# A change to a kernel

A Trainium2 kernel in raw Bass. Each change is traced through the code before it is run; then its result is given, and at the end why.

## The inputs

From the reference program:

~~~python
D_MODEL = 1024
BATCH = 1
SEQ = 2048
DEPTH = 1
N_META = 16
EXPAND = 2
D_MIX = EXPAND * D_MODEL
POOL_WINDOWS = (2, 4, 8, 16)
N_POOL_GROUPS = len(POOL_WINDOWS)
D_POOL = D_MIX // 4
POOL_GROUP = D_POOL // N_POOL_GROUPS
MAX_WINDOW = max(POOL_WINDOWS)
D_SSM = D_MIX - D_POOL
SSM_HEAD_DIM = 64
N_SSM_HEADS = D_SSM // SSM_HEAD_DIM
N_SSM_GROUPS = 4
HEADS_PER_GROUP = N_SSM_HEADS // N_SSM_GROUPS
D_STATE = 128
CONV_WIDTH = 4
CHUNK = 128
D_XBC = D_SSM + 2 * N_SSM_GROUPS * D_STATE
D_IN_PROJ = D_POOL + D_SSM + D_XBC + N_SSM_HEADS
META_PAD = (-N_META) % CHUNK
D_FF = 4 * D_MODEL
EPS = 1e-5
kernel_name = "hymba_pool_ssd_hybrid"
_drawn_inputs = setup_inputs
def setup_inputs(seed: int = 0) -> dict:
    key = jax.random.key(seed)
    ks = jax.random.split(key, 20)
    f32 = jnp.float32
    nrm = lambda k, shape, s: jax.random.normal(k, shape, f32) * s
    dt0 = jnp.exp(jax.random.uniform(ks[8], (DEPTH, N_SSM_HEADS), f32, np.log(1e-3), np.log(1e-1)))
    return {
        "x": nrm(ks[0], (BATCH, SEQ, D_MODEL), 1.0),
        "meta": nrm(ks[1], (N_META, D_MODEL), 1.0),
        "norm_mix_w": 1.0 + nrm(ks[2], (DEPTH, D_MODEL), 0.05),
        "w_in": nrm(ks[3], (DEPTH, D_MODEL, D_IN_PROJ), D_MODEL ** -0.5),
        "pool_w": nrm(ks[4], (DEPTH, N_POOL_GROUPS, POOL_GROUP, POOL_GROUP), POOL_GROUP ** -0.5),
        "pool_scale": 1.0 + nrm(ks[5], (DEPTH, D_POOL), 0.1),
        "conv_w": nrm(ks[6], (DEPTH, CONV_WIDTH, D_XBC), CONV_WIDTH ** -0.5),
        "conv_b": nrm(ks[7], (DEPTH, D_XBC), 0.02),
        "dt_bias": dt0 + jnp.log(-jnp.expm1(-dt0)),
        "a_log": jnp.log(jax.random.uniform(ks[9], (DEPTH, N_SSM_HEADS), f32, 1.0, 16.0)),
        "d_skip": 1.0 + nrm(ks[10], (DEPTH, N_SSM_HEADS), 0.1),
        "ssm_norm_w": 1.0 + nrm(ks[11], (DEPTH, D_SSM), 0.05),
        "w_out": nrm(ks[12], (DEPTH, D_MIX, D_MODEL), D_MIX ** -0.5),
        "norm_ffn_w": 1.0 + nrm(ks[13], (DEPTH, D_MODEL), 0.05),
        "w_ff1": nrm(ks[14], (DEPTH, D_MODEL, D_FF), D_MODEL ** -0.5),
        "w_ff2": nrm(ks[15], (DEPTH, D_FF, D_MODEL), D_FF ** -0.5),
        "norm_f_w": 1.0 + nrm(ks[16], (D_MODEL,), 0.05),
    }
def setup_inputs(seed=0):
    import zlib
    import numpy as np
    out = dict(_drawn_inputs(seed))
    spreads = {}
    factors = {'meta': 2.752, 'conv_b': 2.846}
    for name, (base, spread) in spreads.items():
        noise = np.random.default_rng([zlib.crc32(name.encode()), seed]).standard_normal(out[name].shape)
        drawn = base * np.exp(spread * noise) if base else spread * noise
        out[name] = __import__('jax').numpy.asarray(drawn.astype(out[name].dtype))
    for name, factor in factors.items():
        out[name] = (out[name] * factor).astype(out[name].dtype)
    return out
~~~

## The kernel

This version passes the check below. Parts that the changes do not touch are left out, as marked.

~~~python
from contextlib import ExitStack
import concourse.bass as bass
from concourse import mybir
P = 128
D_MODEL, SEQ, N_META = 1024, 2048, 16
D_POOL, D_SSM, HEAD = 512, 1536, 64
GROUPS, HEADS_PER_GROUP = 4, 6
HEADS = GROUPS * HEADS_PER_GROUP
GW = HEADS_PER_GROUP * HEAD
D_FF = 4096
EPS = 1e-5
FAR = -1e30
# ... lines 13 to 18 left out
CH = TB // P
KT = D_MODEL // P
CONV_TILES = (D_SSM + 2 * GROUPS * P) // P
STEPS = GROUPS * CH
UNITS_G = 8
U_POOL = GROUPS * UNITS_G
U_OUT = U_POOL + D_POOL // P
UNITS = U_OUT + 16
RING = 4
# ... lines 28 to 53 left out
class Signal:
    def __init__(self, sem, per_block, start=1, first=None):
        self.sem, self.per_block, self.start = sem, per_block, start
        self.first = per_block if first is None else first
    def wait(self, eng, b, n):
        assert self.start + n >= 1
        done = self.first + (b - 1) * self.per_block if b else 0
        eng.wait_ge(self.sem, done + (self.start + n))
class Steps:
    def __init__(self, eng, sem):
        self.eng, self.sem, self.n = eng, sem, 0
    def mark(self, ins):
        self.n += 1
        ins.then_inc(self.sem, 1)
        return self.n
    def wait(self, n):
        self.eng.wait_ge(self.sem, n)
    def link(self, ins):
        self.wait(self.mark(ins))
# ... lines 73 to 93 left out
    return sum(conv_tile(m) is not None for m in range(unit_of(b, v) + 1))
# ... lines 95 to 106 left out
def build(nc, x, meta, norm_mix_w, w_in, pool_w, pool_scale, conv_w, conv_b, dt_bias, a_log,
          d_skip, ssm_norm_w, w_out, norm_ffn_w, w_ff1, w_ff2, norm_f_w, out):
    ctx = ExitStack()
    with ctx:
# ... lines 111 to 131 left out
        raw = sb("raw", [P, RING, 1024])
        w_at = nc.sbuf_base
        w_both = sb("w_both", [P, 2, 2, 1024], F32R)
        w_hi, w_lo = w_both[:, :, 0, :], w_both[:, :, 1, :]
# ... lines 136 to 144 left out
        xw = sb("xw", [P, GW])
# ... lines 146 to 149 left out
        S = sb("S", [P, GROUPS, GW])
        hist = sb("hist", [P, CONV_TILES, 3])
        phist = sb("phist", [P, 4, 16])
        tri = sb("tri", [P, P])
# ... lines 154 to 183 left out
        s_both = at("s_both", [P, 2, GW], h_at, F32R)
        xw_both = at("xw_both", [P, 2, GW], h_at + 3072, F32R)
# ... lines 186 to 217 left out
        bank = [ctx.enter_context(nc.psum_tensor(f"bank{i}", [P, 512], F32)) for i in range(4)]
# ... lines 219 to 233 left out
        raw_ready = [sem(f"raw_ready{i}") for i in range(RING)]
        w_hi_ready = sem("w_hi_ready")
        w_lo_ready = sem("w_lo_ready")
        w_stored = [sem(f"w_stored{i}") for i in range(2)]
        w_loaded = [sem(f"w_loaded{i}") for i in range(RING)]
# ... lines 239 to 274 left out
        zc_ps = sig("zc_ps", STEPS)
        xb_ready = sig("xb_ready", STEPS)
        exp_ready = sig("exp_ready", STEPS)
        zs_ready = sig("zs_ready", STEPS)
        xw_ready = sig("xw_ready", STEPS)
        g_ready = sig("g_ready", STEPS)
        cs_split_hi = sig("cs_split_hi", 2 * STEPS, 1, 0)
        s_split_lo = sig("s_split_lo", STEPS, 1, 0)
        xw_split_hi = sig("xw_split_hi", STEPS, 1, 0)
# ... lines 284 to 290 left out
        state_ready = sig("state_ready", STEPS)
# ... lines 292 to 359 left out
        def softplus_rest(steps, rows, n, chunks, part=None):
# ... lines 361 to 372 left out
            steps.link(nc.vector.scalar_tensor_tensor(nv[R, N], nv[R, N], 1.0, s_[R, N],
                                                      ALU.add, ALU.mult))
            steps.link(nc.vector.tensor_scalar(v[R, N], v[R, N], 0.0, None, ALU.max))
            steps.link(nc.vector.scalar_tensor_tensor(dtt[R, N], nv[R, N], 2.0, v[R, N],
                                                      ALU.mult, ALU.add))
            three = "p (c h) -> p c h"
            return nc.vector.scalar_tensor_tensor(
                dA[R, N].rearrange(three, h=HEADS), dtt[R, N].rearrange(three, h=HEADS), -1.0,
                expa[R, :].unsqueeze(1).to_broadcast([rows, chunks, HEADS]), ALU.mult, ALU.mult)
        def put(sp, N, src):
            sp.dma_start(raw[:, N % RING, :].rearrange("p (k c) -> p k c", c=src.shape[2]),
                         src).then_inc(raw_ready[N % RING], 16)
# ... lines 385 to 387 left out
        def unit_weights(N):
            if N < UNITS:
                return w_hi[:, N % 2, :], w_lo[:, N % 2, :]
            j = (N - UNITS) % RING
            return w_ring[:, j, 0, :], w_ring[:, j, 1, :]
        def weights_ready(pe, N):
            if N < UNITS:
                pe.wait_ge(w_lo_ready, N + 1)
            else:
                pe.wait_ge(w_loaded[(N - UNITS) % RING], 32 * ((N - UNITS) // RING + 1))
        PW_SCALED = 7
        PW_TURNED = 10
        FOLDED = [U_OUT + d * 8 + u for d in range(2) for u in range(8) if OUT_ORDER[u] < 2]
        def out_rows(N):
            return 2 * OUT_ORDER[(N - U_OUT) % 8]
        def raw_half(N, kk):
            return raw[:, N % RING, kk * 512:(kk + 1) * 512]
        def scale_rows(act, N):
            if N in FOLDED:
                f = FOLDED.index(N)
                for kk in range(2):
                    act.wait_ge(c_pe, PW_TURNED + 2 * f + kk + 1)
                    last = nc.scalar.activation(raw_half(N, kk), bank[kk][:, :], ACT.Copy)
            else:
                for kk in range(2):
                    w = W_NSSM + out_rows(N) + kk - 4
                    last = nc.scalar.activation(raw_half(N, kk), raw_half(N, kk), ACT.Copy,
                                                scale=par[:, w:w + 1])
            last.then_inc(c_act, 1)
            act.wait_ge(c_act, PW_SCALED + N - U_OUT + 1)
        def high_part(act, N):
            if N >= UNITS:
                return
            act.wait_ge(raw_ready[N % RING], 16 * (N // RING + 1 + (N % RING == 0)))
            if N >= U_OUT:
                scale_rows(act, N)
            if N >= 2:
                act.wait_ge(unit_done.sem, N - 1)
# ... lines 426 to 436 stand in the diff
        x_junk = pre[:, :, :].rearrange("p s t -> p (s t)")[:, 0:D_MODEL]
        x_in = x
# ... lines 439 to 450 left out
        def w1_slot(g):
            j = g % W_RING
            return [w[:, j // 2, (j % 2) * 512:(j % 2 + 1) * 512].rearrange(
                "p (k c) -> p k c", c=P) for w in (w_hi, w_lo)]
# ... lines 455 to 516 left out
        def mixer_plan(b):
            per_group = ITEMS_G if b else UNITS_G
            for g in range(1, GROUPS + 1):
                for c in range(CH):
                    n = g * per_group + 2 * c
                    n1, n2 = (n, (n + 1,)) if g < GROUPS else (None, (pool_item(b) + c,))
                    if b and g < GROUPS and c == CH - 1:
                        n2 = (n + 1, n + 2)
# ... lines 525 to 527 left out
        with nc.Block() as block:
            @block.sync
            def _(sp):
# ... lines 531 to 574 left out
                for n in range(RING):
                    put(sp, n, in_unit(n))
                def store_split(N):
                    sp.wait_ge(w_lo_ready, N + 1)
                    for j, part in enumerate(unit_weights(N)):
                        sp.dma_start(w_scr[N, j], part.bitcast(F32)).then_inc(w_stored[N % 2], 16)
                def load(N, src):
                    if N < UNITS:
                        store_split(N - RING)
                        put(sp, N, src)
                        return
                    if N < UNITS + RING:
                        store_split(N - RING)
                    if N >= UNITS + 2:
                        sp.wait_ge(unit_done.sem, N - RING + 1)
                    if N == UNITS:
                        sp.wait_ge(w_lo_ready, UNITS - 2)
                    if N == UNITS + 1:
                        sp.wait_ge(w_lo_ready, UNITS)
                    if UNITS + 2 <= N < UNITS + RING:
# ... lines 595 to 597 left out
                    for j, part in enumerate(unit_weights(N)):
                        sp.dma_start(part.bitcast(F32), w_scr[N % UNITS, j]
                                     ).then_inc(w_loaded[(N - UNITS) % RING], 16)
# ... lines 601 to 625 left out
                                 ).then_inc(pair_loaded[p % 2], 16)
                for b in range(BLOCKS):
# ... lines 628 to 636 stand in the diff
                        g, j = divmod(n, UNITS_G)
                        if g >= 2 or g == 1 and j >= 5:
                            after = {5: 0, 7: 1, (0 if b else 1): 2, 3: 3}.get(j)
                            done = g if j >= 5 else g - 1
                            if after is not None and 0 < done < GROUPS:
# ... lines 642 to 645 left out
                    for d in range(2):
                        for i, kp in enumerate(OUT_ORDER):
                            load(N0 + U_OUT + d * 8 + i,
# ... lines 649 to 659 left out
                            if b == LAST and (d, i) == (0, 6):
                                yT_ps.wait(sp, b, STEPS)
                                up_out.wait(sp, b, ups(b))
                                state_ready.wait(sp, b, STEPS)
# ... lines 664 to 666 left out
                    if b < LAST:
                        for n in range(RING - 2):
                            load(N0 + UNITS + n, in_unit(n))
# ... lines 670 to 676 left out
                    if b < LAST:
                        for n in (RING - 2, RING - 1):
                            load(N0 + UNITS + n, in_unit(n))
# ... lines 680 to 828 left out
            def _(pool):
# ... lines 830 to 837 left out
                pool.affine_select(out=tri[:, :], in_=ones[:, :], compare_op=ALU.is_ge,
# ... lines 839 to 852 left out
                low_part(pool, 0)
                low_part(pool, 1)
                steps = Steps(pool, pool_sem)
                def inverse_root(b, dst, src, sums, nsum, count, n_out):
                    sums.wait(pool, b, nsum)
                    steps.link(nc.gpsimd.tensor_tensor(src, src, eps[:, 0:n_out], ALU.add))
# ... lines 859 to 879 left out
                for b in range(BLOCKS):
                    N0 = b * UNITS
# ... lines 882 to 891 stand in the diff
                                                    group_tile(g, 1)[:, c * P:(c + 1) * P],
                                                    c_both[:, 0, :].bitcast(F32), ALU.subtract)
                            cs_split_hi.wait(pool, b, 2 * q + 2)
                            nc.gpsimd.tensor_tensor(s_both[:, 1, :], S[:, g, :],
                                                    s_both[:, 0, :].bitcast(F32), ALU.subtract
# ... lines 897 to 901 left out
                        steps.link(nc.gpsimd.tensor_tensor(by_head(ty[:, :]), by_head(xb[:, :]),
                                                           per_head(dsk, 0, g), ALU.mult))
                        def carry():
                            nc.gpsimd.tensor_tensor(by_head(S[:, g, :]), by_head(S[:, g, :]),
                                                    per_head(cd, c, g), ALU.mult
                                                    ).then_inc(scd_ready.sem, 1)
                        gains_ready.wait(pool, b, 1)
# ... lines 909 to 916 stand in the diff
                        if b == 0:
                            yoff_ps.wait(pool, b, q + 1)
# ... lines 919 to 924 stand in the diff
                            if b < LAST and (d, u) == (0, 5):
                                inverse_root(b, rstd[:, :], ss[:, :], next_sumsq, CH, rstd_ready, CH)
                            if b == LAST and (d, u) in RIGHT_SUM_AT:
                                right_sum(*RIGHT_SUM_AT[d, u])
                def left_sum(p, name):
                    a11, a12, a21, a22 = [left_quarter(p, x) for x in ("11", "12", "21", "22")]
                    s1, s2, s34 = w_sum
                    if name == "s1":
# ... lines 933 to 935 left out
                        ins = nc.gpsimd.tensor_tensor(s1[:, :, :], a21, a22, ALU.add)
                    if name == "s2":
# ... lines 938 to 940 left out
                        ins = nc.gpsimd.tensor_tensor(s2[:, :, :], s1[:, :, :], a11, ALU.subtract)
                    if name == "s3":
# ... lines 943 to 946 left out
                        ins = nc.gpsimd.tensor_tensor(s34[:, :, :], a11, a21, ALU.subtract)
                    if name == "s4":
                        pool.wait_ge(w1_sum, 4 * p + 2)
                        pool.wait_ge(w1_lo_dve, lows_before(7 * p + 4, "dve"))
                        ins = nc.gpsimd.tensor_tensor(s34[:, :, :], a12, s2[:, :, :], ALU.subtract)
# ... lines 952 to 1031 left out
            def _(act):
# ... lines 1033 to 1068 left out
                def evac(b, v):
# ... lines 1070 to 1100 left out
                    else:
                        i = n - U_POOL
                        hist_read = steps.mark(nc.scalar.activation(
                            pre[:, s, 0:16], phist[:, i, :], ACT.Copy))
                        nc.scalar.activation(pre[:, s, 16:16 + TB], ps, ACT.Copy)
                        steps.wait(hist_read)
                        nc.scalar.activation(phist[:, i, :], ps[:, TB - 16:TB], ACT.Copy
                                             ).then_inc(up_evac.sem, 1)
                def tanh(b, v):
                    if v is None or item_conv(b, v) is None:
# ... lines 1111 to 1114 left out
                def norm_tile(b, k):
                    hn_ps.wait(act, b, k + 1)
                    nc.scalar.activation(hnT_hi[:, k, :], bank[2 + k % 2][:, :], ACT.Copy,
                                         scale=par[:, W_NMIX + k:W_NMIX + k + 1]
                                         ).then_inc(hn_hi.sem, 1)
                def h_tile(b, k, dst, src):
                    hT_ps.wait(act, b, k + 1)
                    nc.scalar.activation(dst, src, ACT.Copy,
# ... lines 1123 to 1131 left out
                def h_scale(b, t):
                    h_rstd.wait(act, b, 1)
                    h_stored.wait(act, b, 16 * CH)
                    nc.scalar.activation(h[:, t, :], h[:, t, :], ACT.Copy, scale=r2[:, t:t + 1]
                                         ).then_inc(h_scaled.sem, 1)
                def right_high(i):
# ... lines 1138 to 1143 left out
                    if i >= 4:
                        act.wait_ge(unit_done.sem, LAST * UNITS + U_OUT + 8 + (2, 4, 6)[i - 4])
                    src = right_source(i)
                    for s in range(2):
                        k = slice(2 * s, 2 * s + 2)
                        nc.scalar.activation(hi[:, k, :], src[:, k, :], ACT.Copy).then_inc(b_hi, 1)
                def y_high(b, q):
                    g, c = divmod(q, CH)
                    yT_ps.wait(act, b, q + 1)
                    if b and q == 0:
                        hT_stored.wait(act, b - 1, 16)
# ... lines 1155 to 1160 stand in the diff
                                         ).then_inc(yn_ready.sem, 1)
                def y_squares(b, q):
# ... lines 1163 to 1165 left out
                    nc.scalar.activation(yo[:, :], y[:, :], ACT.Square, scale=GW ** -0.5,
# ... lines 1167 to 1176 left out
                for b in range(BLOCKS):
                    N0 = b * UNITS
                    dtT_ps.wait(act, b, 1)
                    nc.scalar.activation(win_tmp[0:2 * HEADS, 0:TB], bank[2][0:2 * HEADS, :], ACT.Copy
# ... lines 1181 to 1184 left out
                    for n in range(ITEMS_G if b else UNITS_G):
                        if b == 0:
                            high_part(act, N0 + n + 2)
                        evac(b, n)
                        if b == 0 and n == 4:
                            act.wait_ge(c_pe, PW_TURNED)
                            for i in range(4):
                                last = nc.scalar.activation(pw[:, i, :], bank[3][:, i * P:(i + 1) * P],
                                                            ACT.Copy,
# ... lines 1194 to 1198 left out
                            nc.scalar.activation(ev[:, :], nv[:, :], ACT.Exp
                                                 ).then_inc(ev_ready.sem, 1)
# ... lines 1201 to 1207 stand in the diff
                            nc.scalar.activation(dte[:, :], dte[:, :], ACT.Exp
                                                 ).then_inc(gains_ready.sem, 1)
                            acsT_ps.wait(act, b, 1)
                            nc.scalar.activation(acsT, bank[3][0:HEADS, :], ACT.Copy
                                                 ).then_inc(acsT_ready.sem, 1)
                    pending = None
                    for q, g, c, n1, n2 in mixer_plan(b):
                        if n1 is not None:
                            if b == 0:
                                high_part(act, N0 + n1 + 2)
                            evac(b, n1)
                            tanh(b, pending)
                        if b:
                            yoff_ps.wait(act, b, q)
                            nc.scalar.activation(c_both[:, 0, :],
                                                 group_tile(g, 1)[:, c * P:(c + 1) * P],
                                                 ACT.Copy).then_inc(cs_split_hi.sem, 1)
                        sums_loaded[c].wait(act, b, 16 * (g + 1))
                        ydiag_ps.wait(act, b, q)
                        for r in range(HEADS_PER_GROUP):
                            o = c * HEADS + g * HEADS_PER_GROUP + r
# ... lines 1229 to 1238 stand in the diff
                        xb_ps.wait(act, b, q + 1)
                        ty_ready.wait(act, b, q)
                        xw_ready.wait(act, b, q)
                        if b == 0:
                            state_ps.wait(act, b, q - 1 if q else 0)
                        nc.scalar.activation(b_both[q % 2][:, 0, :] if b else b_plain[:, q % 2, :],
# ... lines 1245 to 1250 stand in the diff
                            nc.scalar.activation(zs[:, :], bank[3][:, 0:GW], ACT.Copy
                                                 ).then_inc(zs_ready.sem, 1)
                        if q:
                            y_squares(b, q - 1)
# ... lines 1255 to 1266 stand in the diff
                            evac(b, n)
                        pending = n2[-1]
                    y_squares(b, STEPS - 1)
                    y_high(b, STEPS - 2)
                    for d in range(2):
                        for u in range(8):
                            high_part(act, N0 + U_OUT + d * 8 + u + 2)
                            if d == 0 and u == 0:
                                y_norm(b, STEPS - 1)
                            if d == 0 and u < 2:
                                for i in (2 * u, 2 * u + 1):
                                    up_out.wait(act, b, pool_item(b) + i + 1)
                                    nc.scalar.activation(T_hi[:, i, :], F[:, i * TB:(i + 1) * TB],
                                                         ACT.Copy).then_inc(pool_hi.sem, 1)
# ... lines 1281 to 1289 left out
                            if d == 0 and u in (5, 6):
                                rstd_ready.wait(act, b, 1)
                                for t in (2 * (u - 5), 2 * (u - 5) + 1):
                                    nc.scalar.activation(xn[:, t, :], xn[:, t, :], ACT.Copy,
# ... lines 1294 to 1302 left out
                def left_high(g):
# ... lines 1304 to 1316 left out
                    nc.scalar.activation(hi, left_source(g), ACT.Copy).then_inc(w1_hi, 1)
# ... lines 1318 to 1355 left out
                def second_high(q):
# ... lines 1357 to 1371 left out
                    for s in range(2):
                        k = slice(2 * s, 2 * s + 2)
                        nc.scalar.activation(hi[:, k, :], src[:, k, :], ACT.Copy).then_inc(w2_hi, 1)
# ... lines 1375 to 1437 left out
            def _(pe):
# ... lines 1439 to 1580 left out
                def slot1(b, q, g, c):
# ... lines 1582 to 1585 left out
                    if c == 0:
                        up_out.wait(pe, b, g * (ITEMS_G if b else UNITS_G) + 5)
                        if b == 0 and q == 0:
                            state_ready.wait(pe, b, 0)
# ... lines 1590 to 1595 left out
                    if b == 0:
                        zs_ready.wait(pe, b, q)
# ... lines 1598 to 1602 left out
                    nc.tensor.matmul(bank[3][:, GW:GW + P], group_tile(g, 0)[:, cols],
                                     group_tile(g, 1)[:, cols], start=True, stop=True
                                     ).then_inc(zc_ps.sem, 1)
                def y_offset(b, q, g, c):
                    if b == 0:
                        state_ready.wait(pe, b, q)
                        nc.tensor.matmul(bank[7][:, 0:GW], group_tile(g, 1)[:, c * P:(c + 1) * P],
                                         S[:, g, :], start=True, stop=True).then_inc(yoff_ps.sem, 1)
# ... lines 1611 to 1623 left out
                def diagonal(b, q):
                    g_ready.wait(pe, b, q + 1)
                    xw_ready.wait(pe, b, q + 1)
# ... lines 1627 to 1636 left out
                def state(b, q):
                    yo_ready.wait(pe, b, q + 1)
                    if b == 0:
                        xw_ready.wait(pe, b, q + 1)
# ... lines 1641 to 1644 left out
                    for j, (i, o) in enumerate(((0, 0), (0, 1), (1, 0))):
                        mm = nc.tensor.matmul(bank[7][:, 0:GW], b_both[q % 2][:, i, :],
                                              xw_both[:, o, :], start=(j == 0), stop=(j == 2))
                    mm.then_inc(state_ps.sem, 1)
                def running_totals(b):
                    dA_ready.wait(pe, b, 1)
                    nc.tensor.matmul(bank[2][:, 128:128 + NB], tri[:, :], dA[:, :],
# ... lines 1652 to 1654 left out
                for b in range(BLOCKS):
# ... lines 1656 to 1665 left out
                    for n in range(ITEMS_G if b else UNITS_G):
# ... lines 1667 to 1678 left out
                        if b == 0 and n in (1, 2):
# ... lines 1680 to 1682 left out
                            for g in (2 * n - 2, 2 * n - 1):
                                nc.tensor.matmul(bank[4 + g][:, 0:GW],
                                                 m_tok[:, D_SSM + g * P:D_SSM + (g + 1) * P],
                                                 m_xw[:, g * GW:(g + 1) * GW], start=True,
# ... lines 1687 to 1693 left out
                        if b and 1 <= n < 5:
                            for k in (2 * n - 2, 2 * n - 1):
                                if k == 0:
                                    dtT_ready.wait(pe, b, 1)
                                elif k == 1:
                                    nv_ready.wait(pe, b, 1)
# ... lines 1700 to 1710 stand in the diff
                            else:
                                pe.wait_ge(c_act, PW_SCALED)
# ... lines 1713 to 1717 left out
                    for q, g, c, n1, n2 in mixer_plan(b):
                        if n1 is not None:
                            unit(b, n1)
# ... lines 1721 to 1727 left out
                        for n in n2:
# ... lines 1729 to 1733 left out
                    def fold(N):
# ... lines 1735 to 1737 left out
                        else:
                            pe.wait_ge(c_act, PW_SCALED + FOLDED[f - 1] - U_OUT + 1)
                        pe.wait_ge(raw_ready[N % RING], 16 * (N // RING + 1 + (N % RING == 0)))
# ... lines 1741 to 1744 left out
                    def after_mixer(t):
                        if t == 0:
                            xb_ready.wait(pe, b, STEPS)
                        elif t == 2:
                            gated.wait(pe, b, STEPS)
                        elif t == 3:
                            state_ready.wait(pe, b, STEPS)
                    for d in range(2):
                        for u, kp in enumerate(OUT_ORDER):
                            N = b * UNITS + U_OUT + d * 8 + u
# ... lines 1755 to 1841 left out
            def _(dve):
# ... lines 1843 to 1850 left out
                nc.vector.tensor_tensor(
                    m_hT, bank[2][:, 0:128].rearrange("p (k t) -> p k t", t=16),
                    par[:, W_NMIX:W_NMIX + KT].unsqueeze(2).to_broadcast([P, KT, 16]),
                    ALU.mult).then_inc(c_vec, 1)
# ... lines 1855 to 1876 left out
                for k in range(KT):
                    dve.wait_ge(p_hi, k + 1)
                    nc.vector.scalar_tensor_tensor(
                        hnT_lo[:, k, :], bank[k % 2][:, :],
                        par[:, W_NMIX + k:W_NMIX + k + 1], hnT_hi[:, k, :].bitcast(F32),
                        ALU.mult, ALU.subtract).then_inc(p_lo, 1)
# ... lines 1883 to 1922 left out
                def meta_states(n):
# ... lines 1924 to 1929 left out
                    if n == 3:
                        carried.then_inc(state_ready.sem, state_ready.start)
                def taps(b, n):
# ... lines 1933 to 1937 left out
                    for k in (2, 1, 0):
                        w = par[:, W_CONV + 20 * k + ct:W_CONV + 20 * k + ct + 1]
                        ins = nc.vector.scalar_tensor_tensor(
# ... lines 1941 to 1945 left out
                def finish(b, v):
                    if v is None:
                        return
                    s = v % 2
                    if piece_of(b, v):
                        g, c = piece_of(b, v)
                        up_evac.wait(dve, b, v + 1)
                        gated.wait(dve, b, (g - 1) * CH + c + 1 if g else 0)
                        nc.vector.scalar_tensor_tensor(z_part(c), pre[:, s, 0:GW], 1.0,
                                                       acc[:, s, 0:GW], ALU.add, ALU.mult
                                                       ).then_inc(up_out.sem, 1)
                        return
                    n = unit_of(b, v)
                    ct = conv_tile(n)
                    if n < U_POOL:
                        if ct is not None:
                            th_ready.wait(dve, b, convs_upto(b, v))
                        else:
                            up_evac.wait(dve, b, v + 1)
                        g, j = divmod(n, UNITS_G)
                        if n >= UNITS_G and j == 0:
                            state_ps.wait(dve, b, (g - 1) * CH if g >= 2 else 0)
                        nc.vector.scalar_tensor_tensor(group_tile(g, j), pre[:, s, 0:TB], 1.0,
                                                       acc[:, s, 0:TB], ALU.add, ALU.mult
                                                       ).then_inc(up_out.sem, 1)
                        return
                    i = n - U_POOL
                    up_evac.wait(dve, b, v + 1)
                    E_ = TB + 16
                    res = F[:, i * TB:(i + 1) * TB]
                    cur, first = pre[:, s, :], 0
                    bufs = [acc[:, s, :], win_tmp[:, :], acc[:, s, :]]
                    for lev in range(i + 1):
                        sh = 1 << lev
                        lo = first + sh
                        if lev == i:
                            steps.link(nc.vector.tensor_tensor(res, cur[:, 16:E_],
                                                               cur[:, 16 - sh:E_ - sh], ALU.add))
                        else:
                            dst = bufs[lev]
                            steps.link(nc.vector.tensor_tensor(dst[:, lo:E_], cur[:, lo:E_],
                                                               cur[:, first:E_ - sh], ALU.add))
                            cur, first = dst, lo
                    nc.vector.scalar_tensor_tensor(res, res, 1.0 / (2 << i), pre[:, s, 16:E_],
                                                   ALU.mult, ALU.subtract
                                                   ).then_inc(up_out.sem, 1)
                def norm_low(b, k):
                    hn_hi.wait(dve, b, k + 1)
                    nc.vector.scalar_tensor_tensor(
                        hnT_lo[:, k, :], bank[2 + k % 2][:, :],
                        par[:, W_NMIX + k:W_NMIX + k + 1], hnT_hi[:, k, :].bitcast(F32),
                        ALU.mult, ALU.subtract).then_inc(hn_lo.sem, 1)
                def y_finish(b, q):
# ... lines 1999 to 2002 left out
                    if b == 0:
                        zs_ready.wait(dve, b, q + 1)
# ... lines 2005 to 2009 left out
                    steps.link(nc.vector.tensor_tensor(y[:, :], bank[6][:, 0:GW], ty[:, :],
                                                       ALU.add))
                    nc.vector.tensor_tensor(y[:, :], y[:, :], gate, ALU.mult
                                            ).then_inc(gated.sem, 1)
                def state_add(b, q):
# ... lines 2015 to 2017 left out
                    nc.vector.tensor_tensor(S[:, g, :], bank[7][:, 0:GW], S[:, g, :], ALU.add
                                            ).then_inc(state_ready.sem, 1)
                def xw_low(b, q):
                    xw_split_hi.wait(dve, b, q + 1)
                    nc.vector.tensor_tensor(xw_both[:, 1, :], xw[:, :],
                                            xw_both[:, 0, :].bitcast(F32), ALU.subtract
                                            ).then_inc(xw_split_lo.sem, 1)
                def y_low(b, q):
# ... lines 2026 to 2028 left out
                    nc.vector.tensor_tensor(T_lo[tiles],
                                            bank[2][:, 0:GW].rearrange("p (i t) -> p i t", t=P),
# ... lines 2031 to 2038 left out
                        nc.vector.tensor_tensor(lo[:, k, :], src[:, k, :], hi[:, k, :].bitcast(F32),
                                                ALU.subtract).then_inc(b_lo, 1)
# ... lines 2041 to 2046 stand in the diff
                            steps.link(nc.vector.tensor_tensor(
                                v[:, :].rearrange("p (c h) -> p c h", h=HEADS),
                                bank[3][:, 0:NB].rearrange("p (c h) -> p c h", h=HEADS),
                                dtb[:, :].unsqueeze(1).to_broadcast([P, CH, HEADS]), ALU.add))
                            nc.vector.scalar_tensor_tensor(nv[:, :], v[:, :], -1.0, v[:, :],
                                                           ALU.mult, ALU.min
# ... lines 2053 to 2055 left out
                        if n:
                            finish(b, n - 1)
                        if n == 2:
                            ev_ready.wait(dve, b, 1)
                            softplus_rest(steps, P, NB, CH, 0)
# ... lines 2061 to 2067 stand in the diff
                                                             bank[2][:, 256:256 + NB]))
                            nc.vector.tensor_tensor(dte[:, :], alast[:, :], acs[:, :],
                                                    ALU.subtract).then_inc(acs_ready.sem, 1)
                    pending = last_item
                    for q, g, c, n1, n2 in mixer_plan(b):
                        if q == 0:
                            finish(b, pending)
                        if q == 0:
# ... lines 2076 to 2093 stand in the diff
                                [P, HEADS_PER_GROUP, P]), ALU.mult).then_inc(g_ready.sem, 1)
                        xb_ready.wait(dve, b, q + 1)
                        if b:
                            nc.vector.tensor_tensor(b_both[q % 2][:, 1, :],
                                                    bank[4 + q % 2][:, GW:GW + P],
# ... lines 2099 to 2102 left out
                        nc.vector.tensor_tensor(by_head(xdt[:, :]), by_head(xb[:, :]),
                                                per_head(dtt, c, g), ALU.mult)
                        nc.vector.tensor_tensor(by_head(xw[:, :]), by_head(xb[:, :]),
                                                per_head(dtw, c, g), ALU.mult
                                                ).then_inc(xw_ready.sem, 1)
                        if q > 1:
# ... lines 2109 to 2130 stand in the diff
                    y_finish(b, STEPS - 1)
                    state_add(b, STEPS - 1)
                    y_low(b, STEPS - 2)
                    finish(b, pending - 1)
                    finish(b, pending)
# ... lines 2136 to 2141 left out
                    def down_sum(b, d):
                        for t in range(CH):
                            if t < CH - 1:
                                down_ps.wait(dve, b, d * (CH - 1) + t + 1)
                            else:
                                unit_done.wait(dve, b, U_OUT + 8 + 8 * d)
# ... lines 2148 to 2168 left out
                def c_ops(p, i):
# ... lines 2170 to 2182 left out
                    elif m == 6:
                        dve.wait_ge(c_op, 6 * p + 1)
                        ins = nc.vector.tensor_tensor(u2, ps, p1, ALU.add)
                    elif m == 7:
                        ins = nc.vector.tensor_tensor(u3, ps, p1, ALU.add)
                    elif m == 5:
                        dve.wait_ge(c_op, 6 * p + 3)
                        ins = nc.vector.tensor_tensor(c22, ps, u3, ALU.add)
                    elif m == 4:
                        dve.wait_ge(c_op, 6 * p + 4)
                        ins = nc.vector.tensor_tensor(c21, u3, ps, ALU.subtract)
                    else:
                        ins = nc.vector.tensor_tensor(c12, ps, u2, ALU.add)
# ... lines 2196 to 2228 left out
                def accumulate(x, t):
# ... lines 2230 to 2236 left out
                    for n, (name, sign) in enumerate(todo):
# ... lines 2238 to 2240 left out
                        if sign > 0:
                            ins = nc.vector.tensor_tensor(dst, src, dst, ALU.add)
                        else:
                            ins = nc.vector.tensor_tensor(dst, dst, src, ALU.subtract)
                        if n == len(todo) - 1:
                            ins.then_inc(acc_done, 1)
                def final_scale(n):
# ... lines 2248 to 2250 left out
                    nc.vector.scalar_tensor_tensor(
                        final_tile(n), final_tile(n), f_stat[:, 1, n:n + 1], norm_w[:, :],
                        ALU.mult, ALU.mult).then_inc(f_out, 1)
# ... lines 2254 to 2307 left out
~~~

## The check

Each version is built for the chip and then run in the instruction-level simulator with its race detector on. The run must end, and the outputs must be finite and agree with the reference within bounds. A version can fail by a data race, a semaphore race, a deadlock, NaN or inf, wrong values, a read of memory that it has not written, or a refusal by the build. The simulator fills memory that was never written with NaN and refuses most reads of bytes that still belong to an earlier tile.

## Change 1, to the kernel above

~~~diff
--- before.py
+++ after.py
@@ -426,11 +426,11 @@
                 act.wait_ge(w_stored[N % 2], 32 * (N // 2))
             nc.scalar.activation(w_hi[:, N % 2, :], raw[:, N % RING, :], ACT.Copy
                                  ).then_inc(w_hi_ready, 1)
-        def low_part(pool, N):
+        def low_part(eng, N):
             if N >= UNITS:
                 return
-            pool.wait_ge(w_hi_ready, N + 1)
-            nc.gpsimd.tensor_tensor(w_lo[:, N % 2, :], raw[:, N % RING, :],
+            eng.wait_ge(w_hi_ready, N + 1)
+            eng.tensor_tensor(w_lo[:, N % 2, :], raw[:, N % RING, :],
                                     w_hi[:, N % 2, :].bitcast(F32), ALU.subtract
                                     ).then_inc(w_lo_ready, 1)
         xn = F[:, 4 * TB:4 * TB + CH * D_MODEL].rearrange("p (t d) -> p t d", t=CH)
@@ -628,9 +628,9 @@
                     N0 = b * UNITS
                     for n in range(RING, U_OUT):
                         load(N0 + n, in_unit(n))
-                        if n == (8 if b else 10):
+                        if n == (8 if b else 11):
                             store_sums(b)
-                        if n == (8 if b else 11):
+                        if n == (8 if b else 12):
                             sums_stored.wait(sp, b, 16 * GROUPS)
                             for c in range(CH):
                                 load_sums(b, 0, c)
@@ -882,10 +882,7 @@
                     for n in range(UNITS_G):
                         if b and n == 0:
                             inverse_root(b - 1, r2[:, :], ssf[:, :], h_sumsq, CH, h_rstd, CH)
-                        low_part(pool, N0 + n + 2)
                     for q, g, c, n1, n2 in mixer_plan(b):
-                        if b == 0 and n1 is not None:
-                            low_part(pool, N0 + n1 + 2)
                         if b:
                             cs_split_hi.wait(pool, b, 2 * q + 1)
                             nc.gpsimd.tensor_tensor(c_both[:, 1, :],
@@ -909,8 +906,6 @@
                         if b:
                             s_split_lo.wait(pool, b, q + 1)
                             carry()
-                        else:
-                            low_part(pool, N0 + n2[0] + 2)
                         yo_ready.wait(pool, b, q + 1)
                         nc.gpsimd.tensor_tensor(ty[:, :], ty[:, :], yo[:, :], ALU.add
                                                 ).then_inc(ty_ready.sem, 1)
@@ -919,6 +914,8 @@
                             state_ready.wait(pool, b, q)
                             carry()
                     inverse_root(b, rsy[:, :], ssy[:, :], ssy_ready, STEPS, rsy_ready, 1)
+                    if b == 0:
+                        pool.wait_ge(w_lo_ready, U_OUT + 2)
                     for d in range(2):
                         for u in range(8):
                             low_part(pool, N0 + U_OUT + d * 8 + u + 2)
@@ -1155,6 +1152,14 @@
                     nc.scalar.activation(T_hi[:, 4 + 3 * g:7 + 3 * g, c * P:(c + 1) * P],
                                          bank[2][:, 0:GW].rearrange("p (i t) -> p i t", t=P),
                                          ACT.Copy).then_inc(yT_hi.sem, 1)
+                def s_high(b, q):
+                    state_ready.wait(act, b, q)
+                    nc.scalar.activation(s_both[:, 0, :], S[:, q // CH, :], ACT.Copy
+                                         ).then_inc(cs_split_hi.sem, 1)
+                def xw_high(b, q):
+                    xw_ready.wait(act, b, q + 1)
+                    nc.scalar.activation(xw_both[:, 0, :], xw[:, :], ACT.Copy
+                                         ).then_inc(xw_split_hi.sem, 1)
                 def y_norm(b, q):
                     rsy_ready.wait(act, b, q + 1)
                     nc.scalar.activation(y[:, :], y[:, :], ACT.Copy, scale=rsy
@@ -1201,7 +1206,7 @@
                         if b and 1 <= n < 5:
                             for k in (2 * n - 2, 2 * n - 1):
                                 h_tile(b - 1, k, hT[:, k, :], bank[2 + k % 2][:, :])
-                        if n == 6:
+                        if n == (6 if b else 7):
                             acs_ready.wait(act, b, 1)
                             nc.scalar.activation(ea[:, :], acs[:, :], ACT.Exp)
                             nc.scalar.activation(cd[:, :], alast[:, :], ACT.Exp)
@@ -1229,10 +1234,8 @@
                             fall = nc.scalar.activation(E[:, r, :], sums[:, c, r, :], ACT.Relu,
                                                         scale=-1.0, bias=acs[:, o:o + 1])
                         falls = steps.mark(fall)
-                        if b:
-                            state_ready.wait(act, b, q)
-                            nc.scalar.activation(s_both[:, 0, :], S[:, g, :], ACT.Copy
-                                                 ).then_inc(cs_split_hi.sem, 1)
+                        if b and n1 is not None:
+                            s_high(b, q)
                         steps.wait(falls)
                         nc.scalar.activation(E[:, :, :], E[:, :, :], ACT.Exp, scale=-1.0
                                              ).then_inc(exp_ready.sem, 1)
@@ -1245,6 +1248,8 @@
                                              bank[4 + q % 2][:, GW:GW + P], ACT.Copy)
                         nc.scalar.activation(xb[:, :], bank[4 + q % 2][:, 0:GW], ACT.Copy
                                              ).then_inc(xb_ready.sem, 1)
+                        if b and n1 is None:
+                            s_high(b, q)
                         if b == 0:
                             zc_ps.wait(act, b, q + 1)
                             gated.wait(act, b, q)
@@ -1255,12 +1260,12 @@
                         if q > 1:
                             y_high(b, q - 2)
                         tanh(b, n1)
+                        if b and n1 is None:
+                            xw_high(b, q)
                         if q:
                             y_norm(b, q - 1)
-                        if b:
-                            xw_ready.wait(act, b, q + 1)
-                            nc.scalar.activation(xw_both[:, 0, :], xw[:, :], ACT.Copy
-                                                 ).then_inc(xw_split_hi.sem, 1)
+                        if b and n1 is not None:
+                            xw_high(b, q)
                         if b == 0:
                             high_part(act, N0 + n2[0] + 2)
                         for n in n2:
@@ -1700,11 +1705,11 @@
                                 else:
                                     hT_ready.wait(pe, b - 1, k - 1)
                                 h_transposes(b - 1, k, bank[2 + k % 2])
-                        if n == 5:
+                        if n == (5 if b else 6):
                             if b:
                                 hT_ready.wait(pe, b - 1, KT - 1)
                             running_totals(b)
-                        if n == 6:
+                        if n == (6 if b else 7):
                             acs_ready.wait(pe, b, 1)
                             if b:
                                 hT_ready.wait(pe, b - 1, KT)
@@ -2041,6 +2046,8 @@
                 for b in range(BLOCKS):
                     last_item = (ITEMS_G if b else UNITS_G) - 1
                     for n in range(last_item + 1):
+                        if b == 0:
+                            low_part(dve, n + 2)
                         taps(b, n)
                         if n == 0:
                             dt_raw.wait(dve, b, 1)
@@ -2061,7 +2068,7 @@
                         if n == 3:
                             softplus_rest(steps, P, NB, CH, 1)
                             softplus_rest(steps, P, NB, CH, 2).then_inc(dA_ready.sem, 1)
-                        if n == 5:
+                        if n == (5 if b else 6):
                             cs_ready.wait(dve, b, 1)
                             steps.link(nc.vector.tensor_copy(acs[:, :], bank[2][:, 128:128 + NB]))
                             steps.link(nc.vector.tensor_copy(alast[:, :],
@@ -2076,18 +2083,23 @@
                             gains_ready.wait(dve, b, 1)
                             steps.link(nc.vector.tensor_tensor(dtw[:, :], dtt[:, :], dte[:, :],
                                                                ALU.mult))
+                        cb = bank[3][:, GW:GW + P]
+                        def mask():
+                            zc_ps.wait(dve, b, q + 1)
+                            return steps.mark(nc.vector.tensor_tensor(cb, cb, tri[:, :], ALU.mult))
+                        if n1 is None:
+                            masked = mask()
                         if q:
                             y_finish(b, q - 1)
                             state_add(b, q - 1)
                         taps(b, n1)
+                        if b == 0 and n1 is not None:
+                            low_part(dve, n1 + 2)
                         if b and q and c == 0:
                             finish(b, pending)
-                        if b == 0:
-                            zs_ready.wait(dve, b, q + 1)
-                        else:
-                            zc_ps.wait(dve, b, q + 1)
-                        cb = bank[3][:, GW:GW + P]
-                        steps.link(nc.vector.tensor_tensor(cb, cb, tri[:, :], ALU.mult))
+                        if n1 is not None:
+                            masked = mask()
+                        steps.wait(masked)
                         exp_ready.wait(dve, b, q + 1)
                         nc.vector.tensor_tensor(
                             E[:, :, :], E[:, :, :], cb.unsqueeze(1).to_broadcast(
@@ -2109,22 +2121,22 @@
                             y_low(b, q - 2)
                         if b:
                             xw_low(b, q)
-                        if c and n1 is not None or b == 0 and q == STEPS - 1:
-                            finish(b, held if q == STEPS - 1 else pending)
+                        if c and n1 is not None:
+                            finish(b, pending)
                         finish(b, n1)
+                        if n1 is None and c >= 2:
+                            finish(b, pending - 1)
                         yoff_ps.wait(dve, b, q + 1)
                         ty_ready.wait(dve, b, q)
                         ssy_ready.wait(dve, b, q)
                         nc.vector.tensor_tensor(by_head(yo[:, :]), by_head(bank[7][:, 0:GW]),
                                                 per_head(ea, c, g), ALU.mult
                                                 ).then_inc(yo_ready.sem, 1)
+                        if b == 0:
+                            low_part(dve, n2[0] + 2)
                         taps(b, n2[0])
                         if b == 0 and n1 is not None and c == CH - 1:
                             finish(b, n2[-1])
-                        if b == 0 and q == STEPS - 2:
-                            held = pending
-                        elif c and n1 is None and q < STEPS - 1:
-                            finish(b, pending)
                         if len(n2) > 1:
                             finish(b, n2[0])
                         pending = n2[-1]
~~~

### Trace

1. Hunks in diff order.
 - `low_part` takes `eng`; it touches `w_lo`, `w_hi`, `raw`, `w_lo_ready`.
 - SP: `store_sums` moves to n == 11 and the `sums_stored` wait to n == 12 in block 0.
 - Pool: three `low_part` calls leave; a wait `w_lo_ready >= U_OUT + 2` enters before the output loop.
 - ACT: `s_high` and `xw_high` become helpers (`s_both`, `xw_both`, `cs_split_hi`, `xw_split_hi`); the gains move to n == 7 in block 0; `s_high` goes after `xb` and `xw_high` before `y_norm` when n1 is None.
 - PE: `running_totals` moves to 6 and the `acs` transpose to 7 in block 0.
 - DVE: `low_part` added in three places; the `acs` copy moves to 6; the mask of `bank[3][:, GW:GW+P]` becomes `mask()`, waiting on `zc_ps` in every block; the pool-item `finish` calls are rescheduled and `held` goes.

2. Do the DVE calls cover every unit once? UNITS_G = 8, U_POOL = 32, U_OUT = 36. The prelude gives 2..9. For g < 4, n1 + 2 gives 10, 12, .. 32 and n2[0] + 2 gives 11, 13, .. 33. The last group has n2[0] = 32..35, giving 34..37. Pool gives 0 and 1 at the start and 38 onward later. Nothing is missed or doubled.

3. `w_lo_ready` now has two incrementing engines. At the later handover, Pool waits for 38 = U_OUT + 2, which is exactly units 0..37, before it increments for 38. That closes the second handover.

4. The first handover: can DVE's increment for unit 2 come before Pool's for unit 1? DVE's `eng.wait_ge(w_hi_ready, 3)` follows ACT's `high_part(2)`, which waits `unit_done` 1 and `w_stored[0]` 32. Those need `w_lo_ready` 1, hence unit 0 only. Then `pe.wait_ge(w_lo_ready, 2)` could be met by units 0 and 2. An order would follow if unit 0's activations depend on Pool work issued after `low_part(pool, 1)`, such as a first `inverse_root`, whose `steps` is made only after that call. Pool lines 859 to 879 and the DVE preamble are left out, so this remains open and is not counted as certain.

5. Does DVE's wait for high parts deadlock? At prelude n, ACT does `high_part(n + 2)` before `evac(n)`. It needs unit n done and unit n stored; the store waits `w_lo_ready` n + 1, incremented by DVE at n - 2. DVE then waits `w_hi_ready` n + 3. For n = 5: low 7 needs high 7, unit 5 and low 5, all earlier. In the mixer, ACT's `high_part(n1 + 2)` opens step q, while `high_part(n2[0] + 2)` stands late; DVE's matching call stands after `yo_ready`. No printed edge points back.

6. SP: high 10 at q = 0 needs unit 8 stored, done in `load(12)`, after `store_sums` at n == 11. That needs `acsT` from ACT at n == 7, where ACT needs only high 9 and unit 7's store in `load(11)`, which precedes `store_sums`. The shift from 10 to 11 matches the shift of the gains by one item.

7. DVE `acs` copy at 6 feeds ACT and PE at 7; PE's totals at 6 feed the copy. `dA_ready` comes from n == 3. The chain has no cycle.

8. Finishes in block 0: q = 11 finishes 31. q = 12 has taps 32; q = 13 taps 33; q = 14 `finish(pending - 1)` = 32, then taps 34; q = 15 finishes 33; the tail finishes 34 and 35. Each once and in order. Slot 0 of `pre` is released by 32 before evac 34, which ACT reaches at the end of q = 14 after `xw_high`; DVE's `finish(32)` needs nothing later from ACT. In later blocks q = 12 still finishes the group's last item through `if b and q and c == 0`.

9. `s_high` late: `cs_split_hi` gets c first (2q + 1) and S second (2q + 2), both from ACT, so the Pool waits keep their meaning. `xw_high` early: `xw_both` was read by `state(q - 1)`; `xw_ready` q + 1 comes from DVE after `state_add(q - 1)`, so the overwrite is ordered.

10. `mask()` in block 0. The removed line is `zs_ready.wait(dve, b, q + 1)`; its replacement is `zc_ps.wait(dve, b, q + 1)`. On ACT, block 0 does `zc_ps.wait(act, b, q + 1)`, `gated.wait(act, b, q)`, then `nc.scalar.activation(zs[:, :], bank[3][:, 0:GW], ACT.Copy)`. So after the same PE increment, ACT reads columns 0..383 of bank 3 and DVE reads and writes columns 384..511 of the same bank on all 128 partitions. Does anything else order them?

11. Trip q = 0: ACT's `gated` wait is for 0, already met. DVE masks after `zc_ps` 1, `taps(8)` and `low_part(10)`; the latter depends on ACT's `high_part(10)`, which opens the step and precedes the `zs` copy, so it orders nothing. ACT's `zs` copy waits on no DVE event of step q: between `exp_ready` and the copy stand `xb_ps`, `ty_ready` q, `xw_ready` q, `state_ps`, `zc_ps`, `gated` q. None is `g_ready`. In the other direction, DVE reaches the mask and the E product, which reads `cb` again, before its `xb_ready` wait, and `xb_ready` itself precedes `zs`.

12. Middle trip q = 5: `gated` 5 comes from `y_finish(4)`, before the mask in program order, so ACT may copy while DVE masks. Beyond its own mask, the E product waits only `exp_ready` 6; ACT meanwhile makes two short copies and the `zs` copy, while DVE streams 768 elements reading bank 3. Trip q = 15: the mask precedes `y_finish(14)`, whose `gated` increment ACT awaits, so mask and copy are ordered there if the mask has completed; the E product, after it, is not.

13. Are disjoint columns enough? The Trainium skill's PSUM page says ScalarE and VectorE on one bank and quadrant at once raise a collision, even at disjoint columns. The old `zs_ready` wait ordered the pair; the remaining `y_finish` wait on `zs_ready` is for step q - 1. In later blocks ACT makes no such copy, so only block 0 is exposed. The fault stands.

14. Operands: `tensor_tensor` on DVE reads `raw` and `w_hi` in SBUF, 4-byte types at partition 0. This is legal.

15. Weighing: the unordered ACT copy and DVE access in bank 3 rests wholly on printed lines and recurs over block 0's steps. The `w_lo_ready` handover of step 4 depends on unseen lines and ranks second. Deadlock and wrong values found no support. The forecast is a data race by PSUM bank conflict.

Verdict before the run: it fails with a data race (chance of passing: 22 in 100).

### Result

The version failed with a semaphore race.

~~~text
SemaphoreRace: DVE (I-24162) increments semaphore 105:w_lo_ready from 2 to 3 and is not ordered after SP (I-187)'s wait for it >= 2, which can be met by Pool (I-1640) (incremented it to 2) and also by this update: on hardware the wait may pass after either.
~~~

## Trying a fix

Step 4 found it: DVE's unit-2 increment takes 105:w_lo_ready to 3 without following Pool's second, which met SP's wait for 2. DVE's first `low_part` must wait for 2. Separately, steps 10 to 13's bank 3 overlap needs `zs_ready` back in block 0, after `y_finish`.

~~~diff
--- before.py
+++ after.py
@@ -2048,4 +2048,6 @@
                     for n in range(last_item + 1):
                         if b == 0:
+                            if n == 0:
+                                dve.wait_ge(w_lo_ready, 2)
                             low_part(dve, n + 2)
                         taps(b, n)
@@ -2086,7 +2088,7 @@
                         cb = bank[3][:, GW:GW + P]
                         def mask():
-                            zc_ps.wait(dve, b, q + 1)
+                            (zc_ps if b else zs_ready).wait(dve, b, q + 1)
                             return steps.mark(nc.vector.tensor_tensor(cb, cb, tri[:, :], ALU.mult))
-                        if n1 is None:
+                        if b and n1 is None:
                             masked = mask()
                         if q:
@@ -2098,5 +2100,5 @@
                         if b and q and c == 0:
                             finish(b, pending)
-                        if n1 is not None:
+                        if b == 0 or n1 is not None:
                             masked = mask()
                         steps.wait(masked)
~~~

Every DVE increment now follows both Pool increments, and Pool's wait for 38 orders the way back. Pool's first two units need nothing from DVE's loop. The bank 3 wait could deadlock before `y_finish`, because the `zs` copy awaits `gated`; block 0 therefore masks after it, as the passing kernel did. Later blocks keep the early mask. Left-out lines of `slot1` and the rescheduled finishes remain the main risk of another fault. Chance of passing: 81 in 100.

The patched version passed the check.

The run confirms that the patched version passes in the simulator, not on a chip. The wait for 2 cures the reported race. The bank 3 hunks were not tested alone. They give up block 0's early mask and its wait on `zc_ps`; later blocks keep both. "Pool's first two units need nothing from DVE's loop" partly guesses at left-out lines, though the pass is consistent with it. "both Pool increments" means the first two; Pool increments again for unit 38 onward.

## Why change 1 failed

An increment that a wait did not count is safe if it is ordered after that wait, or after the increments that the wait counted. Before the change Pool made all of them in unit order, so each later one followed those counted. Sharing the semaphore between two engines removed that order at the first handover.

On a chip, SP could store and PE could use slot 1 of `w_lo` before Pool has written it. That needs Pool's second subtract to finish after unit 0's matmuls, its store, ACT's third part and DVE's subtract. No run shows whether it happens.

The trace in hindsight. Step 4 found the right handover but left it open, because an `inverse_root` among unseen lines might supply an order. It named PE's wait; SP's `sp.wait_ge(w_lo_ready, N + 1)` appears only in step 5, as a deadlock question. The printed `low_part` has one wait, on `w_hi_ready`, and step 4 itself had traced this back to unit 0 only. The later handover had an explicit `pool.wait_ge(w_lo_ready, U_OUT + 2)`; the earlier one had none in the printed lines.

Step 15 then ranked this second. Unit 2 is handed over at item 0 of block 0, before any mixer step, so it is met before the bank 3 pair of steps 10 to 13.

Step 8 has a false detail: in block 0 `evac` of item 34 does not follow `xw_high`, since both calls to `xw_high` stand under `if b and`. It follows `high_part(act, N0 + n2[0] + 2)`; the order of the finishes does not rest on this.

That pair was not shown by the failing run, and no run tested it alone. The skill's PSUM page supports it as a hazard. The patched version orders it again: `mask()` waits for `zs_ready` q + 1 in block 0, and the early call is limited by `if b and n1 is None`.

To carry over. When increments of one counting semaphore move partly to another engine, check for each wait that every increment it does not count is ordered after that wait, or after the increments that it counts. Letting the new engine wait for the old engine's last count is one way to get that order; any other chain that gives it will do. List every waiter on that semaphore, stores included.
